# A change to a kernel

A Trainium2 kernel in raw Bass. Each change is traced through the code before it is run; then its result is given, and at the end why.

## The inputs

From the reference program:

~~~python
D_MODEL = 1024
BATCH = 1
SEQ = 1024
DEPTH = 2
GRID_W = 64
CTX_LEN = 256
N_MIXERS = 4
N_A = (DEPTH + 3) // N_MIXERS
N_B = (DEPTH + 2) // N_MIXERS
N_C = (DEPTH + 1) // N_MIXERS
N_D = DEPTH // N_MIXERS
EPS = 1e-6
ROPE_THETA = 10000.0
Q_BLOCK = 128
D_RNN = 1280
RG_BLOCKS = 8
RG_BW = D_RNN // RG_BLOCKS
RG_CONV = 4
RG_CONV_LEFT = 2
RG_C = 8.0
NA_HEADS = 16
NA_DH = D_MODEL // NA_HEADS
NA_KR = 8
NA_KC = 16
GQA_HEADS = 16
GQA_KV = 4
GQA_GROUP = GQA_HEADS // GQA_KV
GQA_DH = D_MODEL // GQA_HEADS
DIFF_HEADS = 8
DIFF_DH = D_MODEL // (2 * DIFF_HEADS)
D_FF = 2816
FFN_CONV = 3
kernel_name = 'hybrid_interleaved_diffusion_trunk'
_drawn_inputs = setup_inputs
def setup_inputs(seed: int = 0) -> dict:
    key = jax.random.key(seed)
    ks = iter(jax.random.split(key, 40))
    f32 = jnp.float32
    D = D_MODEL
    def nrm(shape, scale):
        return jax.random.normal(next(ks), shape, f32) * scale
    def gain(shape):
        return 1.0 + nrm(shape, 0.05)
    u = jax.random.uniform(next(ks), (N_A, 2, D_RNN), f32, 0.9, 0.999)
    return {
        'x': nrm((BATCH, SEQ, D), 1.0),
        'c': nrm((BATCH, D), 1.0),
        'ctx': nrm((BATCH, CTX_LEN, D), 1.0),
        'c_ctx': nrm((D,), 1.0),
        'mod_w': nrm((DEPTH, D, 6 * D), 0.5 * D ** -0.5),
        'mod_b': nrm((DEPTH, 6 * D), 0.02),
        'norm1_g': gain((DEPTH, D)),
        'norm2_g': gain((DEPTH, D)),
        'rg_w_in': nrm((N_A, D, 2 * D_RNN), D ** -0.5),
        'rg_conv_w': nrm((N_A, RG_CONV, D_RNN), RG_CONV ** -0.5),
        'rg_conv_b': nrm((N_A, D_RNN), 0.02),
        'rg_wa': nrm((N_A, 2, RG_BLOCKS, RG_BW, RG_BW), RG_BW ** -0.5),
        'rg_ba': nrm((N_A, 2, D_RNN), 0.02),
        'rg_wx': nrm((N_A, 2, RG_BLOCKS, RG_BW, RG_BW), RG_BW ** -0.5),
        'rg_bx': nrm((N_A, 2, D_RNN), 0.02),
        'rg_lam': jnp.log(u) - jnp.log1p(-u),
        'rg_w_out': nrm((N_A, D_RNN, D), D_RNN ** -0.5),
        'na_w_in': nrm((N_B, D, 3 * D), D ** -0.5),
        'na_rpb': nrm((N_B, NA_HEADS, 2 * NA_KR - 1, 2 * NA_KC - 1), 0.1),
        'na_w_out': nrm((N_B, D, D), D ** -0.5),
        'gqa_w_in': nrm((N_C, D, (GQA_HEADS + 2 * GQA_KV) * GQA_DH), D ** -0.5),
        'gqa_q_norm': gain((N_C, GQA_DH)),
        'gqa_k_norm': gain((N_C, GQA_DH)),
        'gqa_w_out': nrm((N_C, GQA_HEADS * GQA_DH, D), (GQA_HEADS * GQA_DH) ** -0.5),
        'diff_w_in': nrm((N_D, D, 3 * D), D ** -0.5),
        'diff_lq1': nrm((N_D, DIFF_DH), 0.1),
        'diff_lk1': nrm((N_D, DIFF_DH), 0.1),
        'diff_lq2': nrm((N_D, DIFF_DH), 0.1),
        'diff_lk2': nrm((N_D, DIFF_DH), 0.1),
        'diff_subln_g': gain((N_D, 2 * DIFF_DH)),
        'diff_w_out': nrm((N_D, D, D), D ** -0.5),
        'ffn_w_up': nrm((DEPTH, D, 2 * D_FF), D ** -0.5),
        'ffn_conv_w': nrm((DEPTH, FFN_CONV, 2 * D_FF), FFN_CONV ** -0.5),
        'ffn_conv_b': nrm((DEPTH, 2 * D_FF), 0.02),
        'ffn_w_down': nrm((DEPTH, D_FF, D), D_FF ** -0.5),
        'final_g': gain((D,)),
    }
def setup_inputs(seed=0):
    import zlib
    import numpy as np
    out = dict(_drawn_inputs(seed))
    spreads = {}
    factors = {'norm2_g': 2.751,
     'rg_conv_b': 2.989,
     'rg_ba': 31.759,
     'rg_bx': 8.0,
     'na_rpb': 41.196,
     'ffn_conv_b': 7.325}
    for name, (base, spread) in spreads.items():
        noise = np.random.default_rng([zlib.crc32(name.encode()), seed]).standard_normal(out[name].shape)
        drawn = base * np.exp(spread * noise) if base else spread * noise
        out[name] = jnp.asarray(drawn.astype(out[name].dtype))
    for name, factor in factors.items():
        out[name] = (out[name] * factor).astype(out[name].dtype)
    return out
~~~

## The kernel

This version passes the check below. Parts that the changes do not touch are left out, as marked.

~~~python
# ... lines 1 to 3 stand in the diff
F32 = mybir.dt.float32
F32R = mybir.dt.float32r
ALU = mybir.AluOpType
ACT = mybir.ActivationFunctionType
AX_X = mybir.AxisListType.X
ds = bass.ds
P = 128
D = 1024
SEQ = 1024
CTX = 256
TOK = SEQ + CTX
KD = D // P
D_RNN = 1280
KR = D_RNN // P
RG_BW = 160
HALF = KR // 2
D_FF = 2816
KF = D_FF // P
N_MOD = 6 * KD
HEADS = 16
DH = 64
ROWS = SEQ // 64
GW = 64
NA_KR, NA_KC = 8, 16
QC = 16
NCB = GW // QC
KC = 32
KC_AT = [min(max(QC * b - NA_KC // 2, 0), GW - KC) for b in range(NCB)]
QR = P // QC
NCH = 5
EPS = 1e-6
MASKED = -1.0e30
BANK = 512
SLOT = 3 * BANK
MISC = 2 * SLOT
MODG = 4 * BANK
MACC = MISC + BANK
LAT = (0, SEQ)
CTXS = (SEQ, TOK)
FIRST_PLACE = (2, 0)
def chunks(ntok):
    return [(c, min(BANK, ntok - c)) for c in range(0, ntok, BANK)]
def segs(ntok):
    return [LAT] if ntok == SEQ else [LAT, CTXS]
RB = RG_BW - P
VECS = [("mod_b", N_MOD), ("norm1_g", 2 * KD), ("c", KD), ("c_ctx", KD), ("rg_lam", 2 * KR), ("rg_ba", 2 * KR), ("final_g", KD),
# ... lines 50 to 73 left out
        self.nc, self.at = nc, at
# ... lines 75 to 83 left out
def build(nc, t, out):
# ... lines 85 to 121 left out
    m.wH = pl.put("wH", [P, 3, D], F32R)
    m.wL = pl.put("wL", [P, 3, D], F32R)
# ... lines 124 to 147 left out
    m.sq = w.put("sq", [P, 2, TOK])
    m.ztmp_p = Plan(nc, a.at).put("ztmp_p", [P, 2, BANK])
    tp = Plan(nc, a.at)
    m.sq_t = tp.put("sq_t", [P, 3, BANK])
# ... lines 152 to 168 left out
    m.S = w.put("S", [P, 2, 2, NCH * P])
# ... lines 170 to 198 left out
    w.at = max(w.at, arena + (KD + 2) * TOK * 4 + 4 * 13 * P * 4)
# ... lines 200 to 202 left out
    m.ps = es.enter_context(nc.psum_tensor("ps", [P, 8 * BANK], F32))
# ... lines 204 to 207 left out
def front(nc, m):
# ... lines 209 to 213 left out
    pr.prev, up.prev, att.prev, att.bias_made = rg, pr, up, rg.bias_made
    in_turn(nc, [rg, pr, up, att])
def back(nc, m):
# ... lines 217 to 220 left out
    up.prev, fin.prev = pr, up
# ... lines 222 to 258 left out
    at = VEC_AT[name] + i
# ... lines 260 to 267 left out
        at = base + RG_BW * b + P
        sp.dma_start(dst[:, :, RB * b:RB * b + RB], w_in[:, :, at:at + RB]).then_inc(landed, 16)
def setup(nc, m):
    t, sem, ps = m.t, m.sem, m.ps
# ... lines 272 to 280 left out
    rooted, inverted, diagonal, spread, rstd_ready = [sem("su_" + n) for n in ("rooted", "inverted", "diagonal", "spread", "rstd_ready")]
# ... lines 282 to 318 left out
    with nc.Block() as block:
# ... lines 320 to 337 left out
        def _(gp):
            mo = Order(gp, const)
            mo(nc.gpsimd.memset(m.ident[:, :], 0.0))
            mo(nc.gpsimd.affine_select(out=m.ident[:, :], in_=m.ident[:, :], compare_op=ALU.not_equal, fill=1.0, base=0,
# ... lines 342 to 358 left out
        def _(pe):
# ... lines 360 to 380 left out
            for c, n in chunks(TOK):
                nc.tensor.matmul(ps[:, RSTD_BANK + c:RSTD_BANK + c + n], m.ones[:, :], m.diag[:, c // P:(c + n) // P, :], start=True, stop=True).then_inc(spread, 1)
# ... lines 383 to 394 left out
        def _(act):
# ... lines 396 to 416 left out
            for i, (c, n) in enumerate(chunks(TOK)):
                act.wait_ge(spread, i + 1)
# ... lines 419 to 426 left out
        def _(dve):
# ... lines 428 to 448 left out
            for n in range(2):
                nc.vector.tensor_tensor(m.wL[:, n, :], m.wraw[:, n, :], m.wH[:, n, :].bitcast(F32), ALU.subtract)
# ... lines 451 to 477 left out
class Pieces:
    BANKS = (7, 6, 5)
    def __init__(self, nc, m, tag, l, which, ntok, ztmp):
        self.nc, self.m, self.l, self.which, self.ntok, self.ztmp = nc, m, l, which, ntok, ztmp
        self.pieces = chunks(ntok)
        self.n = len(self.pieces)
        self.squared, self.added, self.summed, self.rooted, self.inverted, self.diagonal, self.spread_done = [
            m.sem(f"{tag}_{n}") for n in ("squared", "added", "summed", "rooted", "inverted", "diagonal", "spread_done")]
        self.scaled, self.high, self.low = [m.sem(f"{tag}_{n}") for n in ("scaled", "high", "low")]
# ... lines 487 to 489 left out
    def square(self, act, tile, at, n, sq):
        self.nc.scalar.activation(sq, self.m.res[:, tile, at:at + n], ACT.Square).then_inc(self.squared, 1)
    def add(self, gp, count, at, n, sq, squares):
# ... lines 493 to 495 left out
        self.nc.gpsimd.tensor_tensor(acc, acc, sq, ALU.add).then_inc(self.added, 1)
    def sums(self, pe, c, sq, squares, adds):
        nc, m = self.nc, self.m
        at, n = self.pieces[c]
        pe.wait_ge(self.squared, squares)
        pe.wait_ge(self.added, adds)
        for i in range(n // P):
            col = self.BANKS[c] * BANK + i
            nc.tensor.matmul(m.ps[:, col:col + 1], m.acc[:, at + i * P:at + (i + 1) * P], m.ones[:, 0:1], start=True, stop=False)
            ins = nc.tensor.matmul(m.ps[:, col:col + 1], sq[:, i * P:(i + 1) * P], m.ones[:, 0:1], start=False, stop=True)
        ins.then_inc(self.summed, 1)
    def root(self, act, c):
        at, n = self.pieces[c]
# ... lines 509 to 512 left out
    def inverse(self, dve, c):
        nc, m = self.nc, self.m
        at, n = self.pieces[c]
# ... lines 516 to 523 left out
    def spread(self, pe, c):
        nc, m = self.nc, self.m
        n = self.pieces[c][1]
        pe.wait_ge(self.diagonal, c + 1)
        b = self.BANKS[c] * BANK
        nc.tensor.matmul(m.ps[:, b:b + n], m.ones[:, :], m.diag_p[:, 0:n // P, :], start=True, stop=True).then_inc(self.spread_done, 1)
    def rstd(self, c):
        b = self.BANKS[c] * BANK
        return self.m.ps[:, b:b + self.pieces[c][1]]
    def place(self, q):
        c, k = divmod(q, KD)
        at, n = self.pieces[c]
        return c, k, at, n, 0 if at < SEQ else 1
    def z_high(self, act, q):
        m = self.m
        c, k, at, n, s = self.place(q)
# ... lines 540 to 542 left out
    def z(self, dve, q):
        nc, m = self.nc, self.m
        if q < self.n * KD:
            c, k, at, n, s = self.place(q)
            dve.wait_ge(self.spread_done, c + 1)
            if q >= 2:
                dve.wait_ge(self.low, q - 1)
            nc.vector.scalar_tensor_tensor(out=self.ztmp[:, q % 2, 0:n], in0=m.res[:, k, at:at + n], scalar=m.gain[:, self.l, self.which, s, k:k + 1],
                                           in1=self.rstd(c), op0=ALU.mult, op1=ALU.mult).then_inc(self.scaled, 1)
        if q > 0:
            c, k, at, n, s = self.place(q - 1)
            dve.wait_ge(self.high, q)
            nc.vector.scalar_tensor_tensor(out=m.zL[:, k, at:at + n], in0=self.ztmp[:, (q - 1) % 2, 0:n],
                                           scalar=m.mod[:, self.l, s, self.shift + k:self.shift + k + 1],
                                           in1=m.zH[:, k, at:at + n].bitcast(F32), op0=ALU.add, op1=ALU.subtract).then_inc(self.low, 1)
    def wait_z(self, pe, c, k):
        pe.wait_ge(self.low, c * KD + k + 1)
def piece_steps(nc, m, bank, c, at, n, k, wH, wL):
    for i, (w, z) in enumerate(((wH, m.zH), (wH, m.zL), (wL, m.zH))):
        last = nc.tensor.matmul(m.ps[:, (bank + c) * BANK:(bank + c) * BANK + n], w[:, k * P:(k + 1) * P], z[:, k, at:at + n],
                                start=(k == 0 and i == 0), stop=(k == KD - 1 and i == 2))
    return last
def product(nc, ps, slot, ntok, wH, wL, rH, rL, K):
    last = None
    for c, n in chunks(ntok):
        for k in range(K):
            for i, (w, r) in enumerate(((wH, rH), (wH, rL), (wL, rH))):
                last = nc.tensor.matmul(ps[:, slot * SLOT + c:slot * SLOT + c + n], w(k), r(k)[:, c:c + n],
                                        start=(k == 0 and i == 0), stop=(k == K - 1 and i == 2))
    return last
# ... lines 573 to 578 left out
def rglru(nc, m, nxt):
    t, sem, ps = m.t, m.sem, m.ps
# ... lines 581 to 585 left out
    w_high, w_ready = sem("rg_w_high"), sem("rg_w_ready")
# ... lines 587 to 594 left out
    part = Bag()
# ... lines 596 to 734 left out
    def tensor(pe):
        def last_product(s, wH, wL):
            for k in range(KD):
                for i, (w, z) in enumerate(((wH, m.zH), (wH, m.zL), (wL, m.zH))):
# ... lines 739 to 742 left out
        def first_pair():
            for c, u in ((0, 0), (0, 1), (1, 0), (2, 0), (1, 1), (2, 1)):
                at, n = PIECES[c]
                for k in range(KD):
                    if u == 0:
                        pe.wait_ge(z_low, c * KD + k + 1)
                    ins = piece_steps(nc, m, 3 * u, c, at, n, k, m.wH[:, u, :], m.wL[:, u, :])
# ... lines 750 to 756 left out
        for u, unit in enumerate(units):
# ... lines 758 to 764 left out
            if kind in "xg":
                n = B[unit]
                pe.wait_ge(w_ready, n + 1 - MADE)
                wH, wL = m.wH[:, n % 3, :], m.wL[:, n % 3, :]
                if u + 1 == len(units):
                    last_product(s, wH, wL)
                else:
                    product(nc, ps, s, TOK, lambda k: wH[:, k * P:(k + 1) * P], lambda k: wL[:, k * P:(k + 1) * P],
                            lambda k: m.zH[:, k, :], lambda k: m.zL[:, k, :], KD).then_inc(unit_done, 1)
            else:
# ... lines 775 to 779 left out
                mH, mL, st = m.wH[:, n % 3, 0:4 * RG_BW], m.wL[:, n % 3, 0:4 * RG_BW], m.wH[0:3 * RB, (n + 1) % 3, 0:4 * RG_BW]
# ... lines 781 to 796 left out
    def place(q):
        c, k = divmod(q, KD)
        at, n = PIECES[c]
        return k, at, n, 0 if at < SEQ else 1
    READY = 2 * KD
    def z_terms(q):
        k, at, n, s = place(q)
# ... lines 804 to 807 left out
    def z_mid_by_dve(dve, q):
# ... lines 809 to 811 left out
        else:
            k, at, n, s = place(q)
            nc.vector.scalar_tensor_tensor(out=z, in0=m.res[:, k, at:at + n], scalar=gain, in1=m.rstd1[:, at:at + n],
                                           op0=ALU.mult, op1=ALU.mult).then_inc(z_mid_dve, 1)
    def z_high_part(act, q):
        k, at, n, s = place(q)
# ... lines 818 to 827 left out
    def z_low_part(dve, q):
        k, at, n, s = place(q)
# ... lines 830 to 994 left out
    def vector(dve):
        to = Order(dve, taps_order)
        do = Order(dve, dir_order)
        def split(n):
# ... lines 999 to 1003 left out
            if kind in "xg":
                nc.vector.tensor_tensor(m.wL[:, s, :], m.wraw[:, s, :], m.wH[:, s, :].bitcast(F32), ALU.subtract).then_inc(w_ready, 1)
            elif kind == "main":
                nc.vector.tensor_tensor(m.wL[:, s, 0:4 * RG_BW], m.wraw[:, s, 0:4 * RG_BW], m.wH[:, s, 0:4 * RG_BW].bitcast(F32), ALU.subtract).then_inc(w_ready, 1)
# ... lines 1008 to 1020 left out
        def low(h, j):
            dve.wait_ge(x_high, xn(h, j) + 1)
            nc.vector.tensor_tensor(xlow(j), xbuf(j), xhigh(j).bitcast(F32), ALU.subtract).then_inc(x_ready, 1)
# ... lines 1024 to 1082 left out
        low(0, REM)
        conv(0, 0)
        low(0, 0)
        for h in range(2):
            for b in range(NB):
# ... lines 1088 to 1096 left out
                if b + 1 < NB:
                    conv(h, b + 1)
                    prepare(h, b, 1)
                    low(h, b + 1)
# ... lines 1101 to 1103 left out
                elif h == 0:
# ... lines 1105 to 1113 left out
                    low(1, REM)
# ... lines 1115 to 1120 left out
                    low(1, 0)
                    output(0, REM)
                else:
# ... lines 1124 to 1126 left out
                    nxt.low(dve, 0)
                    nxt.low(dve, 1)
                    nxt.low(dve, 2)
# ... lines 1130 to 1134 left out
                    nxt.low(dve, 3)
                    prepare(1, REM, 0)
                    scan(1, REM, 0)
                    nxt.low(dve, 4)
                    output(1, b)
                    nxt.low(dve, 5)
                    prepare(1, REM, 1)
                    scan(1, REM, 1)
                    nxt.low(dve, 6)
                    last_low(b)
                    nxt.low(dve, 7)
# ... lines 1146 to 1154 left out
    part.z_used, part.psum_free, part.unit_done, part.y_out, part.w_ready = z_used, psum_free, unit_done, y_out, w_ready
    part.mod_used, part.mod_copied = mod_used, mod_copied
    part.blocks, part.free_counts, part.whole_x, part.last_y = len(blocks) - MADE, (len(units) + 1) // 2, whole_x, last_y
    part.last_units = U[("o", 1, NB - 1)], U[("g", 1, NB - 1)], U[("g", 1, REM)]
    part.bias_made = bias_made
    part.sync, part.gpsimd, part.tensor, part.scalar, part.vector = sync, gpsimd, tensor, scalar, vector
# ... lines 1161 to 1163 left out
def rg_out(nc, m, norm, nxt):
    sem, ps = m.sem, m.ps
    K = KR
# ... lines 1167 to 1170 left out
    w_high, w_ready, unit_done = sem("p0_w_high"), sem("p0_w_ready"), sem("p0_unit_done")
# ... lines 1172 to 1174 left out
    part = Bag()
    part.w_ready, part.unit_done, part.piece_done = w_ready, unit_done, piece_done
# ... lines 1177 to 1204 left out
    def sq_of(mt):
        return m.sq[:, mt % 2, :]
    def last_sq(c):
        at, n = norm.pieces[c]
        return m.sq[:, LAST % 2, at:at + n]
    def sync(sp):
        rg = part.prev
# ... lines 1212 to 1236 left out
    def w_high_of(act, mt):
        rg = part.prev
# ... lines 1239 to 1255 left out
    def low(dve, k):
        dve.wait_ge(y_high, k + 1)
        nc.vector.tensor_tensor(yL(k), m.zLraw[:, k, :], yH(k).bitcast(F32), ALU.subtract).then_inc(y_low, 1)
    def scalar(act):
# ... lines 1260 to 1264 left out
        def last_square(c):
# ... lines 1266 to 1268 left out
            norm.square(act, LAST, *norm.pieces[c], last_sq(c))
# ... lines 1270 to 1290 left out
    def gpsimd(gp):
        gp.wait_ge(part.prev.last_y, 2)
# ... lines 1293 to 1295 left out
        gp.wait_ge(part.prev.bias_made, 16 * GW)
    def tensor(pe):
# ... lines 1298 to 1311 left out
        for k in range(K + 2):
            for mt, lag in enumerate((0, 0, 2)):
                if not 0 <= k - lag < K:
                    continue
                if k == lag:
                    if mt < 2:
                        pe.wait_ge(part.prev.psum_free[mt], part.prev.free_counts)
                    else:
                        pe.wait_ge(w_ready, 3)
                        pe.wait_ge(part.prev.mod_copied, 4)
                if mt == 0:
                    if k < KD:
                        pe.wait_ge(y_low, k + 1)
                    else:
                        pe.wait_ge(part.prev.last_y, k - KD + 1)
# ... lines 1327 to 1337 left out
        for c, (at, n) in enumerate(norm.pieces):
            for k in range(K):
                if c == 1 and k == 4:
                    norm.sums(pe, 0, last_sq(0), LAST + 1, LAST + 1)
                if c == 2 and k == 7:
                    norm.sums(pe, 1, last_sq(1), LAST + 2, LAST + 1)
                ins = piece_step(LAST, k, c, at, n)
            ins.then_inc(piece_done, 1)
            if c == 1:
                norm.spread(pe, 0)
    def vector(dve):
# ... lines 1349 to 1357 left out
        def last_add(c):
            at, n = norm.pieces[c]
# ... lines 1360 to 1386 left out
    part.w_high, part.w_low, part.high, part.low = w_high_of, w_low_of, high, low
    part.sync, part.scalar, part.gpsimd, part.tensor, part.vector = sync, scalar, gpsimd, tensor, vector
    return part
def project(nc, m, l, w, K, ntok, norm, nxt):
    sem, ps = m.sem, m.ps
# ... lines 1392 to 1395 left out
    w_high, w_ready, unit_done = sem(tag + "w_high"), sem(tag + "w_ready"), sem(tag + "unit_done")
# ... lines 1397 to 1400 left out
    part = Bag()
    part.w_ready, part.unit_done, part.piece_done = w_ready, unit_done, piece_done
# ... lines 1403 to 1412 left out
    def sq_of(mt):
        return m.sq[:, mt % 2, 0:ntok]
    def last_sq(c):
        at, n = norm.pieces[c]
        return m.sq[:, LAST % 2, at:at + n]
# ... lines 1418 to 1428 left out
    def scalar(act):
# ... lines 1430 to 1439 left out
        def last_square(c):
# ... lines 1441 to 1443 left out
            norm.square(act, LAST, *norm.pieces[c], last_sq(c))
# ... lines 1445 to 1471 left out
    def tensor(pe):
# ... lines 1473 to 1493 left out
        for c, (at, n) in enumerate(norm.pieces):
            for k in range(K):
                if c == 1 and k == 4:
                    norm.sums(pe, 0, last_sq(0), LAST + 1, LAST + 1)
                if c == 2 and k == 7:
                    norm.sums(pe, 1, last_sq(1), LAST + 2, LAST + 1)
                ins = products(s, k, c * BANK, n, at, k == 0, k == K - 1)
            ins.then_inc(piece_done, 1)
            if c == 1:
                norm.spread(pe, 0)
    def vector(dve):
# ... lines 1505 to 1518 left out
        def last_add(c):
            at, n = norm.pieces[c]
# ... lines 1521 to 1549 left out
    part.sync, part.scalar, part.gpsimd, part.tensor, part.vector = sync, scalar, gpsimd, tensor, vector
    return part
def ffn(nc, m, l, ntok, norm, tail, nxt):
    t, sem, ps = m.t, m.sem, m.ps
    def place(i):
        return (i + FIRST_PLACE[l]) % 3
    tag = f"f{l}_"
    raw_in = [sem(tag + f"raw_in{i}") for i in range(3)]
    w_high, w_ready = sem(tag + "w_high"), sem(tag + "w_ready")
# ... lines 1559 to 1561 left out
    item_done, item_added = sem(tag + "item_done"), sem(tag + "item_added")
    part = Bag()
    part.w_ready, part.unit_done, part.item_done, part.item_added = w_ready, unit_done, item_done, item_added
# ... lines 1565 to 1574 left out
    with_mod = l == 0
# ... lines 1576 to 1587 left out
    def tail_sq(c, mt):
        return m.sq_t[:, (KD * c + mt) % 3, 0:tail.pieces[c][1]]
    def slot(first, k):
        return (k if first else k + 1) % 3
    def raw_count(first, i, k):
        if first:
            return 16 * (k // 3 + 1)
        s = (k + 1) % 3
        before = 2 if s == 0 else 1
        return 32 * i - 32 + 16 * before + 16 * ((k - (s - 1) % 3) // 3 + 1)
    def block_list(part):
        out = []
        for kind, j in part:
            out += [("d", 0), ("d", 1)] if kind == "d" else [(kind, j)]
        return out
    def sync(sp):
        def group(part_, i, b0, u0, first):
            for k, (kind, j) in enumerate(block_list(part_)):
                load(kind, i, j, slot(first, k), b0 + k)
        def load(kind, i, j, s, b):
            if b < 3:
                sp.wait_ge(part.prev.w_ready, KD if b else KD - 1)
            else:
                sp.wait_ge(w_ready, b - 2)
            if kind == "d":
                sp.dma_start(m.wraw[:, place(s), :], down[2 * i - 2 + j]).then_inc(raw_in[s], 16)
            else:
                col = (0 if kind == "g" else D_FF) + P * (2 * i + j)
                sp.dma_start(m.wraw[:, place(s), :].rearrange("p (k n) -> p k n", k=KD), up[:, :, col:col + P]).then_inc(raw_in[s], 16)
        program(sp, group)
        for j in range(2):
            load("d", NG, j, slot(False, j), BLOCKS + j)
    def gpsimd(gp):
        for q in range(MOD_STEPS if with_mod else 0):
            if q > 0:
                gp.wait_ge(mod_used, q)
            gp.dma_start(m.modw[:, :], mod_w[q % KD * P:(q % KD + 1) * P, q // KD * MODG:(q // KD + 1) * MODG]).then_inc(mod_in, 16)
        gp.wait_ge(norm.summed, norm.n)
        tail.clear(gp)
        for c in range(tail.n):
            if c == 1:
                nxt.early_gpsimd(gp)
            for mt in range(KD - 1):
                tail.add(gp, 7 * c + mt + 1, *tail.pieces[c], tail_sq(c, mt), KD * c + mt + 1)
    def tensor(pe):
        def modulation(q):
            pe.wait_ge(mod_in, 16 * (q + 1))
            mod_step(nc, m, q % KD, m.modw).then_inc(mod_used, 1)
        def free(first, i, u):
# ... lines 1637 to 1665 stand in the diff
            if with_mod and i in TURN_GROUPS:
                pe.wait_ge(mod_row, TURN_GROUPS.index(i) + 1)
                mod_turn(nc, m).then_inc(mod_T, 1)
            if first:
                first_pair()
                if with_mod:
                    modulation(1)
                k = u = 2
            for kind, j in part_[k:]:
                if kind != "d":
                    s = u % 2
                    pe.wait_ge(psum_free[s], free(first, i, u))
                    pe.wait_ge(w_ready, b0 + k + 1)
                    wH, wL = m.wH[:, place(slot(first, k)), :], m.wL[:, place(slot(first, k)), :]
                    if (i, kind, j) == LAST:
                        for c, (at, n) in enumerate(banks):
                            for q in range(KD):
                                ins = piece_steps(nc, m, 3 * s, c, at, n, q, wH, wL)
                            ins.then_inc(unit_done, 1)
                        u += 1
                        k += 1
                        continue
                    product(nc, ps, s, ntok, lambda n: wH[:, n * P:(n + 1) * P], lambda n: wL[:, n * P:(n + 1) * P],
                            lambda n: m.zH[:, n, :], lambda n: m.zL[:, n, :], KD).then_inc(unit_done, 1)
                    if with_mod and first:
                        modulation(u)
                    if with_mod and part_ is BODY and (kind, j) == ("g", 1):
                        modulation(2 * i + 3)
                    u += 1
                    k += 1
                else:
                    pe.wait_ge(w_ready, b0 + k + 2)
                    pe.wait_ge(h_ready, 2 * i)
                    for mt in range(KD):
                        s = u % 2
                        if mt == 1:
                            by_bank(i, slot(first, k), slot(first, k + 1))
                            u += 1
                            continue
                        pe.wait_ge(psum_free[s], free(first, i, u))
                        product(nc, ps, s, ntok, lambda n: m.wH[:, place(slot(first, k + n)), mt * P:(mt + 1) * P],
                                lambda n: m.wL[:, place(slot(first, k + n)), mt * P:(mt + 1) * P],
                                lambda n: m.hH[:, n, :], lambda n: m.hL[:, n, :], 2).then_inc(unit_done, 1)
                        if with_mod and part_ is BODY and mt == 0:
                            modulation(2 * i + 2)
                        u += 1
                    k += 2
        def by_bank(i, s0, s1):
            for c, (at, n) in enumerate(banks):
                pe.wait_ge(bank_free, len(banks) * (i - 1) + c + 1)
                for k, s in enumerate((s0, s1)):
                    wH, wL = m.wH[:, place(s), P:2 * P], m.wL[:, place(s), P:2 * P]
                    for q, (w, h) in enumerate(((wH, m.hH), (wH, m.hL), (wL, m.hH))):
                        ins = nc.tensor.matmul(ps[:, at:at + n], w, h[:, k, at:at + n], start=(k == 0 and q == 0), stop=(k == 1 and q == 2))
            ins.then_inc(unit_done, 1)
        def item(c, mt):
            j = KD * c + mt
            at, n = tail.pieces[c]
            if j < 6:
                pe.wait_ge(psum_free[j // 3], free(False, NG, j // 3))
            else:
                pe.wait_ge(item_added, j - 5)
            b = j % 6 * BANK
            for k in range(2):
                s = slot(False, k)
                wH, wL = m.wH[:, place(s), mt * P:(mt + 1) * P], m.wL[:, place(s), mt * P:(mt + 1) * P]
                for i, (w, h) in enumerate(((wH, m.hH), (wH, m.hL), (wL, m.hH))):
# ... lines 1733 to 1735 left out
        if with_mod:
# ... lines 1737 to 1739 left out
        for c in range(tail.n):
            pe.wait_ge(h_ready, KF + c)
            for mt in range(KD):
                if (c, mt) == (1, LATE):
                    tail.sums(pe, 0, tail_sq(0, KD - 1), KD, KD)
                if KD * c + mt == KD + LATE + 3:
                    tail.spread(pe, 0)
                if (c, mt) == (2, 5):
                    tail.sums(pe, 1, tail_sq(1, KD - 1), 2 * KD, 2 * KD - 1)
                item(c, mt)
    def early_scalar(act):
        act.wait_ge(raw_in[0], 16)
        act.wait_ge(part.prev.unit_done, KD - 1)
        nc.scalar.activation(m.wH[:, place(0), :], m.wraw[:, place(0), :], ACT.Copy).then_inc(w_high, 1)
    def scalar(act):
        def split(first, i, u0, k, n=1):
            for k in range(k, k + n):
                s = slot(first, k)
                act.wait_ge(raw_in[s], raw_count(first, i, k))
                if first and k < 3:
                    act.wait_ge(part.prev.piece_done, norm.n)
                else:
                    act.wait_ge(unit_done, u0 + (k - 2 if first else [1, 9, 9, 10, 11, 12][k - 3]))
                nc.scalar.activation(m.wH[:, place(s), :], m.wraw[:, place(s), :], ACT.Copy).then_inc(w_high, 1)
# ... lines 1764 to 1818 left out
        def square(c, mt):
            j = KD * c + mt
            act.wait_ge(item_added, j + 1)
# ... lines 1822 to 1826 left out
            tail.square(act, mt, *tail.pieces[c], tail_sq(c, mt))
# ... lines 1828 to 1848 left out
    def early_vector(dve):
        dve.wait_ge(w_high, 1)
        nc.vector.tensor_tensor(m.wL[:, place(0), :], m.wraw[:, place(0), :], m.wH[:, place(0), :].bitcast(F32), ALU.subtract).then_inc(w_ready, 1)
    def vector(dve):
        def split(first, i, b0, k, n=1):
            for k in range(k, k + n):
                s = slot(first, k)
                dve.wait_ge(w_high, b0 + k + 1)
                nc.vector.tensor_tensor(m.wL[:, place(s), :], m.wraw[:, place(s), :], m.wH[:, place(s), :].bitcast(F32), ALU.subtract).then_inc(w_ready, 1)
# ... lines 1858 to 1874 left out
        def group(part_, i, b0, u0, first):
# ... lines 1876 to 1879 left out
            for kind, j in part_:
                s = u % 2
                if kind != "d":
# ... lines 1883 to 1900 left out
                    if with_mod and i in ROW_GROUPS and (kind, j) == ("g", 1):
# ... lines 1902 to 1908 left out
                else:
                    for mt in range(KD):
# ... lines 1911 to 1922 left out
                        if with_mod and i in TURN_GROUPS and mt == 0:
# ... lines 1924 to 1927 left out
        def last_unit(order, src, done, col, slot):
# ... lines 1929 to 1933 left out
            def low(at, end):
                dve.wait_ge(h_high, KF - 1 + full)
                return nc.vector.tensor_tensor(m.hL[:, 1, at:end], m.V[:, at:end], m.hH[:, 1, at:end].bitcast(F32), ALU.subtract)
# ... lines 1937 to 1940 left out
            for c, (at, n) in enumerate(banks):
                if at in edge:
# ... lines 1943 to 1945 left out
                    low(at - 1, at).then_inc(h_ready, 1)
# ... lines 1947 to 1953 left out
                ins = low(at, end)
# ... lines 1955 to 1972 left out
        def add(c, mt):
            j = KD * c + mt
            at, n = tail.pieces[c]
# ... lines 1976 to 1978 left out
            nc.vector.scalar_tensor_tensor(out=r, in0=ps[:, j % 6 * BANK:j % 6 * BANK + n], scalar=m.mod[:, l, g, 5 * KD + mt:5 * KD + mt + 1], in1=r,
                                           op0=ALU.mult, op1=ALU.add).then_inc(item_added, 1)
        program(dve, group)
        if with_mod:
# ... lines 1983 to 2016 left out
    part.mod_used = mod_used
    part.early_scalar, part.early_vector = early_scalar, early_vector
    part.sync, part.scalar, part.gpsimd, part.tensor, part.vector = sync, scalar, gpsimd, tensor, vector
    return part
def fcol(m, l, row, col):
    at = VEC_AT["ffn_conv_b"] + l * 2 * KF if row == 3 else VEC_AT["ffn_conv_w"] + (l * 3 + row) * 2 * KF
    return m.vec[:, ds(col + at, 1)]
def attention(nc, m, norm):
    t, sem, ps = m.t, m.sem, m.ps
    def place(i):
        return (i + FIRST_PLACE[0]) % 3
    raw_in = [sem("na_raw_in0"), sem("na_raw_in1")]
    w_high, w_ready = sem("na_w_high"), sem("na_w_ready")
    spilled, constants = sem("na_spilled"), sem("na_constants")
    kq_done, kq_high, kq_low = [sem("na_" + n) for n in ("kq_done", "kq_high", "kq_low")]
# ... lines 2032 to 2036 left out
    NP = KD
    NR = 2 * NCB
    NT = NP * NR
    w_in = t["na_w_in"][0].rearrange("(k p) n -> p k n", p=P)
    part = Bag()
# ... lines 2042 to 2055 left out
    CUTS = [(2, 4), (8, 9), (11, 14), (16, 20), (24, 26), (28, 30), (32, 35), (40, 40)]
    FINISHED_AT = {0: 0, 2: 1, 3: 2, 5: 3, 6: 4}
# ... lines 2058 to 2066 left out
    BLOCKS = N_FIRST + 2 * (NP - 1)
    LAST_BLOCK = 3 * KF
    LAST_UNIT = 2 * KF + KD * (KF // 2 - 1) + len(chunks(TOK)) - 1
    def where(g):
        i, it = divmod(g, NR)
        return i, it // 2, it % 2
# ... lines 2073 to 2077 left out
    def block_done(eng, n):
        if n < 2:
            eng.wait_ge(kq_done, PER)
# ... lines 2081 to 2084 left out
        else:
            j = (n - N_FIRST) // 2 + 1
            eng.wait_ge(kq_done, PER * j + (3 if (n - N_FIRST) % 2 == 0 else 5))
# ... lines 2088 to 2092 left out
    def sync(sp):
        def raw(n):
# ... lines 2095 to 2098 left out
            else:
                sp.wait_ge(part.prev.w_ready, LAST_BLOCK - 2 + n)
            dst = m.wraw[:, place(n % 2), :]
# ... lines 2102 to 2112 left out
        def bias(s):
            if s >= NP * NCB:
# ... lines 2115 to 2125 left out
        def values(s):
            if s >= NP * NCB:
# ... lines 2128 to 2134 left out
        def context(i):
            if i >= NP:
# ... lines 2137 to 2149 left out
        sp.wait_ge(part.prev.item_added, 2 * KD)
# ... lines 2151 to 2166 left out
        sp.wait_ge(part.prev.mod_used, 3 * KD)
# ... lines 2168 to 2177 left out
        for s in range(NP * NCB):
# ... lines 2179 to 2182 left out
            if s + 2 == NP // 2 * NCB:
# ... lines 2184 to 2191 left out
        store_o(NP - 1)
        sp.wait_ge(o_out, 16 * NP)
    def w_low(gp, n):
# ... lines 2195 to 2197 left out
        b = place(n % 3)
        nc.gpsimd.tensor_tensor(m.wL[:, b, :], m.wraw[:, place(n % 2), :], m.wH[:, b, :].bitcast(F32), ALU.subtract).then_inc(w_ready, 1)
    def early_gpsimd(gp):
        pass
    def early_vector(dve):
        dve.wait_ge(w_high, 1)
        nc.vector.tensor_tensor(m.wL[:, place(0), :], m.wraw[:, place(0), :], m.wH[:, place(0), :].bitcast(F32), ALU.subtract).then_inc(w_ready, 1)
    def gpsimd(gp):
# ... lines 2206 to 2211 left out
        gp.wait_ge(norm.low, norm.n * KD)
# ... lines 2213 to 2218 left out
        for g in range(NT):
            i, it = divmod(g, NR)
            scale(g)
            if it == 1:
                w_low(gp, 20 + 2 * i)
            elif it == 4:
                w_low(gp, 21 + 2 * i)
    def tensor(pe):
# ... lines 2227 to 2259 left out
                    pe.wait_ge(*((pT_dve, g) if hd else (pT_act, 2 * g - 1)))
                for c in range(MAIN):
                    ins = transpose(g, hd, c)
                ins.then_inc(t_done, 1)
            if g == 0:
                evacuated(pe, 17)
            else:
                pe.wait_ge(pT_act, 2 * g)
                pe.wait_ge(o_ready, g)
            for hd in range(2):
                ins = transpose(g, hd, MAIN)
            ins.then_inc(t_done, 1)
        def values(g):
            i, cb, h = where(g)
            s = g // 2
            if g >= 1:
                pe.wait_ge(o_ready, g)
            if h == 0:
                pe.wait_ge(v_in[s % 3], 64 * (s // 3 + 1))
                if cb == 0:
                    pe.wait_ge(ctx_in[i % 2], 16 * (i // 2 + 1))
            pe.wait_ge(pT_dve, g + 1)
            pe.wait_ge(pT_act, 2 * g + 2)
            for c, (at, n) in enumerate(chunk_list(h)):
                v = m.v[0:n, s % 3, KEY_ROW[h] // 4 + c, :] if at < LOCAL[h] else m.vctx[:, i % 2, (at - LOCAL[h]) // P, :]
                for hd in range(2):
                    p0 = DH * hd
                    ins = nc.tensor.matmul(ps[p0:p0 + DH, O_AT:O_AT + P], v[:, p0:p0 + DH], m.pT[0:n, hd, c, :], start=(c == 0), stop=(c == NCH - 1))
            ins.then_inc(o_done, 1)
        def fill(j, lo, hi):
            for x in range(lo, hi):
                p, k = divmod(x, KD)
                kind, at, n = PIECES[p]
                b = N_FIRST + 2 * (j - 1) + (0 if kind == "k" else 1)
                if k == 0:
                    if p in (0, 3):
                        pe.wait_ge(w_ready, b + 1)
                    if (j, p) == (1, 0):
                        evacuated(pe, 18)
                    else:
                        pe.wait_ge(kq_low, PER * j + p)
                wH, wL = m.wH[:, place(b % 3), k * P:(k + 1) * P], m.wL[:, place(b % 3), k * P:(k + 1) * P]
                for i, (w, z) in enumerate(((wH, m.zH), (wH, m.zL), (wL, m.zH))):
                    ins = nc.tensor.matmul(ps[:, FILL_BANK * BANK:FILL_BANK * BANK + n], w, z[:, k, at:at + n],
                                           start=(k == 0 and i == 0), stop=(k == KD - 1 and i == 2))
                if k == KD - 1:
# ... lines 2306 to 2327 stand in the diff
            for n in blocks:
                pe.wait_ge(w_ready, n + 1)
                for q in range(per):
                    k = per * (n - ROUND_BLOCKS[x][0]) + q
                    for e, (hf, tt, b) in enumerate(items):
                        if k == 0:
                            if x == 0 and b < 5:
                                pe.wait_ge(kq_low, [bank for _, _, _, bank in FIRST_PIECES].index(b) + 1)
                            elif x > 0:
                                evacuated(pe, [at - 8 + i for i, item in enumerate(ROUNDS[x - 1]) if item[2] == b][0])
                        c = (hf if x == 1 else q) * BANK
                        wH, wL = m.wH[:, place(n % 3), c:c + BANK], m.wL[:, place(n % 3), c:c + BANK]
                        zH, zL = m.zH[:, k, tt * P:(tt + 1) * P], m.zL[:, k, tt * P:(tt + 1) * P]
                        for i, (z, w) in enumerate(((zH, wH), (zL, wH), (zH, wL))):
                            ins = nc.tensor.matmul(ps[:, b * BANK:(b + 1) * BANK], z, w, start=(k == 0 and i == 0), stop=(k == KD - 1 and i == 2))
                        if k == KD - 1:
                            ins.then_inc(v_done, 1)
                if n not in V_LAST:
                    ins.then_inc(v_block, 1)
        first_pair()
        v_round(0, ROUND_BLOCKS[0])
        v_round(1, ROUND_BLOCKS[1])
        v_round(2, ROUND_BLOCKS[2][:2])
        scores(0)
        v_round(2, ROUND_BLOCKS[2][2:])
        fill(1, 0, CUTS[0][1])
        for g in range(NT):
            i, it = divmod(g, NR)
            w = (it + 1) % NR
            j = i + 1 if w else i + 2
            a0 = CUTS[w - 1][1] if w else 0
# ... lines 2359 to 2368 stand in the diff
        values(NT - 1)
    def split(act, n):
        if n >= BLOCKS:
            return
        act.wait_ge(raw_in[n % 2], 16 * (n // 2 + 1))
        if n == 0:
            act.wait_ge(part.prev.unit_done, LAST_UNIT)
        elif n < 3:
            act.wait_ge(part.prev.item_done, 3 * KD)
        else:
            block_done(act, n - 3)
        nc.scalar.activation(m.wH[:, place(n % 3), :], m.wraw[:, place(n % 2), :], ACT.Copy).then_inc(w_high, 1)
    def early_scalar(act):
        split(act, 0)
    def piece(j, p):
        kind, at, n, b = FIRST_PIECES[p] if j == 0 else (*PIECES[p], FILL_BANK)
        high, low = ((m.kH, m.kL) if kind == "k" else (m.qH, m.qL))
        high, low, src = high[j % 2][:, at:at + n], low[j % 2][:, at:at + n], ps[:, b * BANK:b * BANK + n]
        if kind == "q":
            high, low = [x.rearrange("p (b r c) -> p r b c", b=NCB, c=QC) for x in (high, low)]
            src = src.rearrange("p (r b c) -> p r b c", b=NCB, c=QC)
        return kind, high, low, src
    def scalar(act):
        def exp(g, hd):
            act.wait_ge(s_biased, 2 * g + hd + 1)
            s = m.S[:, g % 2, hd, 0:WIDTH[g % 2]]
            nc.scalar.activation(s, s, ACT.Exp, scale=-1.0, bias=m.rowstat[:, g % 2, hd:hd + 1],
                                 accum_out=m.rowstat[:, g % 2, 2 + hd:3 + hd]).then_inc(exp_done, 1)
        def turned(g):
            act.wait_ge(t_done, 3 * g + 1)
            nc.scalar.activation(m.pT[:, 0, 0:MAIN, :].rearrange("p c q -> p (c q)"), ps[:, T_BANK[0] * BANK:(T_BANK[0] + 1) * BANK], ACT.Copy).then_inc(pT_act, 1)
            act.wait_ge(t_done, 3 * g + 3)
            nc.scalar.activation(m.pT[:, :, MAIN, :], ps[:, REST_AT:REST_AT + 2 * P].rearrange("p (h q) -> p h q", h=2), ACT.Copy).then_inc(pT_act, 1)
        def high(j, p):
            kind, dst, _, src = piece(j, p)
            act.wait_ge(kq_done, PER * j + p + 1)
            if (j, p) == (1, 0):
                act.wait_ge(v_out, 16 * len(ITEMS))
            nc.scalar.activation(dst, src, ACT.Copy, scale=SCALE if kind == "k" else 1.0).then_inc(kq_high, 1)
        def v_copy(x):
            for e in range(ROUND_AT[x], ROUND_AT[x] + len(ROUNDS[x]), 2):
                act.wait_ge(v_done, e + 1)
                if x > 0:
                    act.wait_ge(v_out, 16 * ROUND_AT[x])
                b = ITEMS[e][2]
                nc.scalar.activation(m.vstage[:, e % 8, :], ps[:, b * BANK:(b + 1) * BANK], ACT.Copy).then_inc(v_act, 1)
# ... lines 2415 to 2439 left out
        for g in range(NT):
            i, it = divmod(g, NR)
# ... lines 2442 to 2444 left out
            if it in FINISHED_AT and i + 1 < NP:
                high(i + 1, FINISHED_AT[it])
            turned(g)
            if it == 1:
                split(act, 20 + 2 * i)
            elif it == 4:
                split(act, 21 + 2 * i)
    def vector(dve):
# ... lines 2453 to 2463 left out
            dve.wait_ge(exp_done, 2 * g + 2)
            nc.vector.reciprocal(m.rowstat[:, g % 2, 4:6], m.rowstat[:, g % 2, 2:4]).then_inc(recip, 1)
            dve.wait_ge(recip, g + 1)
            x = m.S[:, g % 2, 0, 0:WIDTH[g % 2]]
            nc.vector.tensor_scalar(x, x, m.rowstat[:, g % 2, 4:5], None, ALU.mult).then_inc(scaled[0], 1)
        def turned(g):
            dve.wait_ge(t_done, 3 * g + 2)
            nc.vector.tensor_copy(m.pT[:, 1, 0:MAIN, :].rearrange("p c q -> p (c q)"), ps[:, T_BANK[1] * BANK:(T_BANK[1] + 1) * BANK]).then_inc(pT_dve, 1)
        def out(g):
            i, cb, h = where(g)
            dve.wait_ge(o_done, g + 1)
            if g % NR == 0 and i >= 2:
                dve.wait_ge(o_out, 16 * (i - 1))
            nc.vector.tensor_copy(grid(m.oT[i % 2][:, :])[:, QR * h:QR * h + QR, QC * cb:QC * cb + QC],
                                  ps[:, O_AT:O_AT + P].rearrange("p (r c) -> p r c", c=QC)).then_inc(o_ready, 1)
        def low(j, p):
            kind, high, dst, src = piece(j, p)
            dve.wait_ge(kq_high, PER * j + p + 1)
            if kind == "k":
                nc.vector.scalar_tensor_tensor(out=dst, in0=src, scalar=SCALE, in1=high.bitcast(F32), op0=ALU.mult, op1=ALU.subtract).then_inc(kq_low, 1)
            else:
                nc.vector.tensor_tensor(dst, src, high.bitcast(F32), ALU.subtract).then_inc(kq_low, 1)
        def v_copy(x):
            for e in range(ROUND_AT[x] + 1, ROUND_AT[x] + len(ROUNDS[x]), 2):
                dve.wait_ge(v_done, e + 1)
                if x > 0:
                    dve.wait_ge(v_out, 16 * ROUND_AT[x])
                b = ITEMS[e][2]
                nc.vector.tensor_copy(m.vstage[:, e % 8, :], ps[:, b * BANK:(b + 1) * BANK]).then_inc(v_dve, 1)
        for q in range(5, 8):
            norm.z(dve, q)
        norm.inverse(dve, 2)
        for q in range(8, norm.n * KD + 1):
            norm.z(dve, q)
        dve.wait_ge(spilled, 16 * KD)
        for p in range(PER):
            low(0, p)
        v_copy(0)
        v_copy(1)
        bias_and_max(0, 0)
        bias_and_max(0, 1)
        v_copy(2)
        inverse(0)
        for g in range(NT):
            i, it = divmod(g, NR)
# ... lines 2509 to 2518 stand in the diff
        out(NT - 1)
    part.early_scalar, part.early_gpsimd, part.early_vector = early_scalar, early_gpsimd, early_vector
    part.sync, part.scalar, part.gpsimd, part.tensor, part.vector = sync, scalar, gpsimd, tensor, vector
    return part
def final(nc, m, norm):
    ps = m.ps
    normed, turned, low_half, high_half, stored = [m.sem("fin_" + n) for n in ("normed", "turned", "low_half", "high_half", "stored")]
    part = Bag()
    NT = SEQ // P
    PER = BANK // P
    def early_scalar(act):
        pass
    def early_gpsimd(gp):
        pass
    def scaled(dve, q):
        c, k = divmod(q, KD)
        at, n = norm.pieces[c]
        dve.wait_ge(norm.spread_done, c + 1)
        r = m.res[:, k, at:at + n]
        nc.vector.scalar_tensor_tensor(out=r, in0=r, scalar=vcol(m, "final_g", k), in1=norm.rstd(c), op0=ALU.mult, op1=ALU.mult).then_inc(normed, 1)
    def early_vector(dve, q):
        scaled(dve, q)
    def sync(sp):
        for i in range(NT):
            sp.wait_ge(low_half, i + 1)
            sp.wait_ge(high_half, i + 1)
            sp.dma_start(m.out[0, i * P:(i + 1) * P, :], m.outT[:, i, :]).then_inc(stored, 16)
        sp.wait_ge(stored, 16 * NT)
    def gpsimd(gp):
        pass
    def half(i):
        return (i % 3) * 2 * BANK
    def tensor(pe):
        def turn(i):
            pe.wait_ge(normed, KD * (i // PER + 1))
            if i < 3:
                pe.wait_ge(part.prev.item_added, 2 * KD)
            else:
                pe.wait_ge(low_half, i - 2)
                pe.wait_ge(high_half, i - 2)
            for k in range(KD):
                ins = nc.tensor.transpose(ps[:, half(i) + k * P:half(i) + (k + 1) * P], m.res[:, k, i * P:(i + 1) * P], m.ident[:, :])
            ins.then_inc(turned, 1)
        norm.sums(pe, 1, m.sq_t[:, (2 * KD - 1) % 3, :], 2 * KD, 2 * KD - 1)
        turn(0)
        norm.spread(pe, 1)
# ... lines 2565 to 2584 left out
    part.early_scalar, part.early_gpsimd, part.early_vector = early_scalar, early_gpsimd, early_vector
    part.sync, part.scalar, part.gpsimd, part.tensor, part.vector = sync, scalar, gpsimd, tensor, vector
# ... lines 2587 to 2591 left out
def kernel(**inputs):
    import numpy as _np
    import concourse.bacc as _bacc
    from concourse import mybir as _mybir
    from concourse.bass_utils import run_bass_kernel_spmd as _run
# ... lines 2597 to 2607 left out
~~~

## The check

Each version is built for the chip and then run in the instruction-level simulator with its race detector on. The run must end, and the outputs must be finite and agree with the reference within bounds. A version can fail by a data race, a semaphore race, a deadlock, NaN or inf, wrong values, a read of memory that it has not written, or a refusal by the build. The simulator fills memory that was never written with NaN and refuses most reads of bytes that still belong to an earlier tile.

## Change 1, to the kernel above

~~~diff
--- before.py
+++ after.py
@@ -1,3 +1,4 @@
+import itertools
 from contextlib import ExitStack
 import concourse.bass as bass
 from concourse import mybir
@@ -1637,29 +1638,27 @@
             return u // 2 if first else 6 * i + (u // 2 - 4)
         def first_pair():
             for c, (at, n) in enumerate(norm.pieces):
-                for u in range(2):
-                    wH, wL = m.wH[:, place(u), :], m.wL[:, place(u), :]
-                    if c == 0:
+                for k, u in itertools.product(range(KD), range(2)):
+                    if c == 0 and norm.n == 3:
+                        if (k, u) == (0, 1):
+                            norm.spread(pe, 1)
+                        if (k, u) == (2, 1):
+                            norm.sums(pe, 2, m.sq[:, (KD - 1) % 2, norm.pieces[2][0]:], KD + 2, KD)
+                        if (k, u) == (4, 0):
+                            norm.spread(pe, 2)
+                    if c == 0 and norm.n == 2:
+                        if (k, u) == (2, 0):
+                            norm.sums(pe, 1, m.sq[:, (KD - 1) % 2, norm.pieces[1][0]:], KD + 1, KD)
+                        if (k, u) == (3, 0):
+                            norm.spread(pe, 1)
+                    if (c, k) == (0, 0):
                         pe.wait_ge(w_ready, u + 1)
-                    if (c, u) == (0, 1) and norm.n == 3:
-                        norm.spread(pe, 2)
-                    for k in range(KD):
-                        if (c, u) == (0, 0) and norm.n == 3:
-                            if k == 1:
-                                norm.spread(pe, 1)
-                            if k == 5:
-                                norm.sums(pe, 2, m.sq[:, (KD - 1) % 2, norm.pieces[2][0]:], KD + 2, KD)
-                        if (c, u) == (0, 0) and norm.n == 2:
-                            if k == 4:
-                                norm.sums(pe, 1, m.sq[:, (KD - 1) % 2, norm.pieces[1][0]:], KD + 1, KD)
-                            if k == 6:
-                                norm.spread(pe, 1)
-                        if u == 0:
-                            norm.wait_z(pe, c, k)
-                        ins = piece_steps(nc, m, 3 * u, c, at, n, k, wH, wL)
-                    if c == norm.n - 1:
+                    if u == 0:
+                        norm.wait_z(pe, c, k)
+                    ins = piece_steps(nc, m, 3 * u, c, at, n, k, m.wH[:, place(u), :], m.wL[:, place(u), :])
+                    if (c, k) == (norm.n - 1, KD - 1):
                         ins.then_inc(unit_done, 1)
-                    if with_mod and (c, u) == (1, 0):
+                    if with_mod and (c, k, u) == (1, KD - 1, 0):
                         modulation(0)
         def group(part_, i, b0, u0, first):
             k = u = 0
@@ -2306,22 +2305,22 @@
                     ins.then_inc(kq_done, 1)
         def first_pair():
             for c, (at, n) in enumerate(norm.pieces):
-                for u in range(2 if c < 2 else 1):
+                for k, u in itertools.product(range(KD), range(2 if c < 2 else 1)):
                     if c == 0:
-                        pe.wait_ge(w_ready, u + 1)
-                        pe.wait_ge(part.prev.item_added, 2 * KD + 3 * (u + 1))
-                    if (c, u) == (0, 1):
-                        norm.spread(pe, 2)
-                    for k in range(KD):
-                        if (c, u) == (0, 0):
-                            if k == 1:
-                                norm.spread(pe, 1)
-                            if k == 5:
-                                norm.sums(pe, 2, m.sq_t[:, (3 * KD - 1) % 3, :], 3 * KD, 3 * KD - 2)
-                        if u == 0:
-                            norm.wait_z(pe, c, k)
-                        ins = piece_steps(nc, m, 3 * u, c, at, n, k, m.wH[:, place(u), :], m.wL[:, place(u), :])
-                    ins.then_inc(kq_done, 1)
+                        if (k, u) == (0, 1):
+                            norm.spread(pe, 1)
+                        if (k, u) == (2, 1):
+                            norm.sums(pe, 2, m.sq_t[:, (3 * KD - 1) % 3, :], 3 * KD, 3 * KD - 2)
+                        if (k, u) == (4, 0):
+                            norm.spread(pe, 2)
+                        if k == 0:
+                            pe.wait_ge(w_ready, u + 1)
+                            pe.wait_ge(part.prev.item_added, 2 * KD + 3 * (u + 1))
+                    if u == 0:
+                        norm.wait_z(pe, c, k)
+                    ins = piece_steps(nc, m, 3 * u, c, at, n, k, m.wH[:, place(u), :], m.wL[:, place(u), :])
+                    if k == KD - 1:
+                        ins.then_inc(kq_done, 1)
         def v_round(x, blocks):
             items, at = ROUNDS[x], ROUND_AT[x]
             per = 1 if x == 1 else 2
@@ -2359,10 +2358,10 @@
             a1, b1 = CUTS[w]
             if g + 1 < NT:
                 scores(g + 1)
+            if j < NP:
+                fill(j, a0, a1)
             if g >= 1:
                 values(g - 1)
-            if j < NP:
-                fill(j, a0, a1)
             turn(g)
             if j < NP:
                 fill(j, a1, b1)
@@ -2509,10 +2508,10 @@
             if g + 1 < NT:
                 bias_and_max(g + 1, 0)
                 bias_and_max(g + 1, 1)
+            if it in FINISHED_AT and i + 1 < NP:
+                low(i + 1, FINISHED_AT[it])
             if g >= 1:
                 out(g - 1)
-            if it in FINISHED_AT and i + 1 < NP:
-                low(i + 1, FINISHED_AT[it])
             turned(g)
             if g + 1 < NT:
                 inverse(g + 1)
~~~

### Trace

1. Hunks in order.
   - An `itertools` import.
   - `ffn.tensor.first_pair`: the loops become piece `c`, then `k`, then `u`. `spread(1)`, `sums(2)`, `spread(2)` move, as do the `norm.n == 2` calls. Banks `3 * u + c`, semaphores `w_ready`, `low`, `unit_done`, `summed`, `spread_done`.
   - `attention.tensor.first_pair`: the same interleave, with `kq_done` and `item_added`.
   - Attention PE loop: `fill(j, a0, a1)` now precedes `values(g - 1)`.
   - Attention DVE loop: `low` now precedes `out(g - 1)`.

2. Last two hunks: does the new order close a cycle? DVE's `low(i+1, F[it])` waits `kq_high`, ACT's `high` waits `kq_done`, and `fill` raises that.
   - it=0: w=1, a0=`CUTS[0][1]`=4, a1=8. `fill(j,4,8)` ends with x=7, the last step of piece 0, and `FINISHED_AT[0]` is 0.
   - it=2: x=14..15 ends piece 1.
   - it=3: x=20..23 ends piece 2.
   - it=5: x=30..31 ends piece 3.
   - it=6: x=35..39 ends piece 4.
   
   Each piece ends in the first `fill`, now ahead of `values(g-1)`. `high` and `low` can therefore finish before `out(g-1)`, and PE's first `fill` needs nothing from `out(g-1)`. In `turn(g)`, `o_ready >= g` comes from `out(g-1)`, which needs only `values(g-1)`, issued just before. The next piece's `kq_low` wait (x=8, second `fill` of it=0) is met by the low at it=0. No cycle in the printed lines.

3. Attention `first_pair`, banks. u=0 uses banks 0, 1, 2 and u=1 uses 3, 4, because `range(2 if c < 2 else 1)` leaves out (c=2, u=1). `BANKS = (7, 6, 5)` puts rstd(2) in bank 5. Does `sums(2)` overwrite an item not yet added in bank 5? It waits `squared >= 24`, and the square of item 23 waits `item_added >= 24`. Bank 5 is free by then, and no product of this pair enters it. That suspicion closes.

4. Attention waits. `spread(1)` at (0,1) still follows `wait_z(0,0)` and one product, as before. `sums(2)` at (2,1) now follows `w_ready >= 2`, where it used to precede it. Could `w_ready` 2 need `root(2)`, which needs `sums(2)`? The ACT order between `root(2)` and `split(1)` stands in omitted lines, so this stays undecided. `spread(2)` at (4,0) needs `diagonal >= 3`. DVE makes that in `inverse(2)` after `z(7)`, and `z(7)` needs only `spread_done >= 1` and ACT. PE has passed `sums(2)` by then, so those printed lines have no cycle.

5. FFN `first_pair`, semaphore counts. `unit_done` rises at (c,k)=(n-1,7) for u=0 and again for u=1: two increments, as in the old code. `modulation(0)` runs after (1,7,0), with `wait_z(1,7)` demanding `low >= 16`; the old place had the same guarantee, so the reads of rstd(0) and rstd(1) in banks 7 and 6 are over. `w_ready >= u+1` is awaited at (0,0) for both u before their first operands are read. `w_ready` 2 again precedes `sums(2)`, and the deciding DVE/ACT order is omitted here too.

6. FFN with `norm.n == 2`: pieces 0 and 1, u=1 in banks 3 and 4, rstd in 7 and 6. `sums(1)` at (2,0) and `spread(1)` at (3,0) precede every c=1 product. PE needs only `low` up to 3 by that point, which piece 0 supplies. No bank overlaps.

7. FFN with `norm.n == 3` (the l=0 layer, 1280 tokens: pieces 512, 512, 256). Product bank for (c=2, u=1): 3*1+2 = 5, columns 2560..2815. rstd(2): `b = self.BANKS[c] * BANK` = 5*512 = 2560, width 256. The columns are identical. Who still reads them when the product writes?

8. Old order: all eight k of (c=2, u=0) ran first. The last `wait_z(2,7)` asked for `low >= 24`. DVE raises low 24 in `z(24)`, after the scaled step of q=23 has finished, so bank 5 had no reader left when u=1 started.

9. New order at c=2:
   - (k=0,u=0): `wait_z(2,0)` waits `low >= 2*8+0+1` = 17, then writes bank 2.
   - (k=0,u=1): `if u == 0` skips any wait, and `piece_steps(..., 3 * u, c, ...)` writes bank 5 with `start=True`.

   Low 17 is raised inside `z(17)`, for q=16. The steps scaled 18..23 come later in the DVE stream, and each reads `in1=self.rstd(c)`, bank 5. Their only waits are `spread_done >= 3` and `low >= q-1`.

10. Does anything order those reads before the write? PE's waits between are none at (2,0,1), then `low >= 18` at k=1. For q=18, DVE waits `low >= 17`, the same event that frees PE. The read of 2560..2815 and the matmul write of 2560..2815 are therefore both released by low 17, with no semaphore between them. At the middle trip k=4, `low >= 21` still leaves the reads of q=22 and q=23 open. Only k=7 has the full guarantee, seven u=1 writes too late.

11. Consequence under the page rules. The Trainium skill's PSUM page says a TensorE write and a VectorE access to one bank and quadrant at once collide, and reading while a matmul runs needs a different bank or at least a different quadrant. Besides the collision, `start=True` overwrites rstd(2), so the z of channel tiles 2..7 for context tokens would be scaled by partial products. Is the `sq` operand of `sums(2)` affected? No; its tile and its waits `KD + 2` and `KD` are unchanged.

12. Weighing. The unordered bank 5 write against the rstd(2) reads exists on every schedule, since no wait covers it, and the first FFN meets it before the attention changes run. Wrong values would follow, but a run with the race detector should name the race first. A deadlock through `w_ready` 2 before `sums(2)` rests on omitted lines and ranks lower. Expected: failure by a data race in PSUM bank 5, between PE's (c=2, u=1) products and DVE's `norm.z` of q=18..23.

Verdict before the run: it fails with a data race (chance of passing: 4 in 100).

### Result

The version failed with a data race.

~~~text
PsumBankConflict: PSUM bank conflict (core 0): PE WRITE(ps) and the earlier DVE READ(ps) both use PSUM bank 5, partitions 0-31, and nothing orders them: the earlier instruction is DVE instruction #395 and engine PE is only synchronized with DVE instructions through #394.
Prior Instruction I-17573 : DVE TensorScalarPtr wait:S[n01_low]>=17 out=[dt.float32@ztmp_p_88_set:[[1024, 128], [1, 256]]] in=[dt.float32@res_80_set+3584:[[10240, 128], [1, 256]], dt.float32@gain_55_set+26:[[64, 128], [1, 1]], dt.float32@ps_set+2560:[[4096, 128], [1, 256]]] op0=AluOpType.mult reverse0=False op1=AluOpType.mult reverse1=False apply_transpose=False is_tensor_scalar_addr=False is_scalar_tensor_tensor=True is_tensor_tensor_scan=False negate_second_output=False  update:S[n01_scaled]++1
Current Instruction I-5416 :  PE Matmult out=[dt.float32@ps_set+2560:[[4096, 128], [1, 256]]] in=[dt.float32r@zH_73_set+1024:[[10240, 128], [1, 256]], dt.float32r@wH_64_set:[[3072, 128], [1, 128]]] start_tensor_calc=True stop_tensor_calc=False tile_size=(128, 128) tile_position=(0, 0) 
~~~

## Trying a fix

Steps 7 to 10 found this: DVE #395, released by `n01_low` 17, reads columns 2560..2815 of bank 5, and PE's write there is ordered only through #394. Piece 2 must finish u=0, hence `low >= 24`, before u=1; attention's pair omits that product.

~~~diff
--- before.py
+++ after.py
@@ -1639,5 +1639,5 @@
         def first_pair():
             for c, (at, n) in enumerate(norm.pieces):
-                for k, u in itertools.product(range(KD), range(2)):
+                for k, u in itertools.product(range(KD), range(2)) if c < 2 else [(k, u) for u in range(2) for k in range(KD)]:
                     if c == 0 and norm.n == 3:
                         if (k, u) == (0, 1):
~~~

For piece 2, `wait_z(2,7)` again precedes every u=1 product, so all eight reads of rstd(2) are finished. Pieces 0 and 1 stay interleaved, and `unit_done` still rises twice. The failed run had passed the FFN's early `w_ready` 2 wait. What remains is a fault hidden behind it: attention's same wait before `sums(2)`, or its reordered fills, where the omitted ACT order and bank constants matter. A pass is likelier. Chance of passing: 83 in 100.

The patched version passed the check.

The run confirms the patch (on the simulator, not on a chip). It cures the fault, giving up the interleave for piece 2 alone; pieces 0 and 1 keep it. The cause's "must finish u=0, hence `low >= 24`" asks for more than is needed: `low >= 23`, raised in `z(23)` after the scaled read of q = 23, already frees bank 5. The attention hunks passed only together with the rest.

## Why change 1 failed

The deciding rule is in the message: two engines' accesses to one PSUM bank and partitions must be ordered. The Trainium skill's PSUM page says that such an overlap raises `PSUM_COLLISION` and spoils reads. Before the change the order was borrowed: in piece 2, u = 1 has no wait of its own, and the u = 0 loop, run to its end, had already passed `wait_z(2, 7)`. On a chip a late read would also get products instead of rstd, so the result could be harmed (not run).

The trace in hindsight. The verdict before the run was right, and steps 7 to 10 decided it. Step 10 is false in "Only k=7 has the full guarantee, seven u=1 writes too late". At k=6 the wait is low >= 23, raised in `z(23)` after the scaled read of q = 23, so bank 5 has no reader left. The exposed u=1 steps are k = 0 to 5, six. Step 2 is false in saying that `out(g-1)` "needs only `values(g-1)`": where g-1 is a multiple of `NR` and its i is at least 2, `out` also waits for `o_out`, a wait that the change leaves as it was. Steps 4 and 5 left the `w_ready` order open on left-out lines. The patched version keeps that order in both `first_pair` functions and passes, so it does not deadlock in the simulator.

To carry over. When nested loops are swapped, as the loops over u and k are here, list which bank each unit writes and who last reads it, and check that a wait passed before the first write in the new order, not only the last, covers that reader's final read.
